# Two more raw landing slots for the down-projection weight stream, with the SBUF layout rearranged to hold them

A Trainium2 kernel in raw Bass, reviewed for correctness before it was run.

## The reference

~~~python
import math
import jax, jax.numpy as jnp
from jax import lax
import numpy as np
D_MODEL = 2048
BATCH = 1
SEQ = 256
DEPTH = 1
CHUNK = 64
EPS = 1e-6
MIX_WIDTH = D_MODEL
RET_HEAD_DIM = 128
RET_WIDTH = MIX_WIDTH // 2
RET_HEADS = RET_WIDTH // RET_HEAD_DIM
ROPE_BASE = 10000.0
SWA_HEAD_DIM = 64
SWA_WIDTH = MIX_WIDTH - RET_WIDTH
SWA_HEADS = SWA_WIDTH // SWA_HEAD_DIM
SWA_GQA_RATIO = 8
SWA_KV_HEADS = SWA_HEADS // SWA_GQA_RATIO
SWA_WINDOW = 128
WINDOW_CHUNKS = SWA_WINDOW // CHUNK
RET_COLS = 4 * RET_WIDTH
SWA_Q_COLS = SWA_HEADS * SWA_HEAD_DIM
SWA_KV_COLS = SWA_KV_HEADS * SWA_HEAD_DIM
SWA_COLS = SWA_Q_COLS + 2 * SWA_KV_COLS
IN_COLS = RET_COLS + SWA_COLS
D_FF = ((8 * D_MODEL // 3 + 255) // 256) * 256
CONV_WIDTH = 3
NEG_INF = -1e30
kernel_name = "hybrid_retention_swa_sink_convglu"
def rms_norm(x, g):
    xf = x.astype(jnp.float32)
    y = xf * lax.rsqrt(jnp.mean(xf * xf, axis=-1, keepdims=True) + EPS)
    return (y * g.astype(jnp.float32)).astype(x.dtype)
def rotary(x, pos):
    d = x.shape[-1]
    half = d // 2
    inv_freq = ROPE_BASE ** (-jnp.arange(half, dtype=jnp.float32) / half)
    ang = pos[:, None] * inv_freq[None, :]
    cos = jnp.cos(ang)[None, :, None, :]
    sin = jnp.sin(ang)[None, :, None, :]
    xf = x.astype(jnp.float32)
    x1, x2 = xf[..., :half], xf[..., half:]
    return jnp.concatenate([x1 * cos - x2 * sin, x1 * sin + x2 * cos], axis=-1).astype(x.dtype)
def retention(q, k, v, g, gn_gain):
    B, T, H, d = q.shape
    NC = T // CHUNK
    log_gamma = jnp.log1p(-jnp.exp2(-5.0 - jnp.arange(H, dtype=jnp.float32)))
    idx = jnp.arange(CHUNK, dtype=jnp.float32)
    decay_intra = jnp.exp(log_gamma[:, None, None] * jnp.abs(idx[:, None] - idx[None, :]))
    decay_q = jnp.exp((idx[:, None] + 1.0) * log_gamma[None, :])
    decay_k = jnp.exp((CHUNK - 1.0 - idx)[:, None] * log_gamma[None, :])
    decay_chunk = jnp.exp(CHUNK * log_gamma)
    qc = q.reshape(B, NC, CHUNK, H, d)
    kc = k.reshape(B, NC, CHUNK, H, d)
    vc = v.reshape(B, NC, CHUNK, H, d)
    s = jnp.einsum('bnqhd,bnkhd->bnhqk', qc, kc) * decay_intra[None, None]
    o_intra = jnp.einsum('bnhqk,bnkhe->bnqhe', s, vc)
    def step(S, inp):
        qi, ki, vi = inp
        o = jnp.einsum('bqhd,bhde->bqhe', qi, S) * decay_q[None, :, :, None]
        S = S * decay_chunk[None, :, None, None] + jnp.einsum(
            'bkhd,bkhe->bhde', ki * decay_k[None, :, :, None], vi)
        return S, o
    S0 = jnp.zeros((B, H, d, d), jnp.float32)
    xs = (jnp.moveaxis(qc, 1, 0), jnp.moveaxis(kc, 1, 0), jnp.moveaxis(vc, 1, 0))
    _, o_inter = lax.scan(step, S0, xs)
    o = (o_intra + jnp.moveaxis(o_inter, 0, 1)).astype(jnp.float32).reshape(B, T, H, d)
    mu = jnp.mean(o, axis=-1, keepdims=True)
    var = jnp.mean(jnp.square(o - mu), axis=-1, keepdims=True)
    on = ((o - mu) * lax.rsqrt(var + EPS)).reshape(B, T, H * d) * gn_gain.astype(jnp.float32)
    return (jax.nn.silu(g.astype(jnp.float32)) * on).astype(q.dtype)
def swa_sink_attention(q, k, v, sinks):
    B, T, Hq, d = q.shape
    Hkv = k.shape[2]
    G = Hq // Hkv
    NC = T // CHUNK
    W = WINDOW_CHUNKS
    qc = q.reshape(B, NC, CHUNK, Hkv, G, d)
    kc = k.reshape(B, NC, CHUNK, Hkv, d)
    vc = v.reshape(B, NC, CHUNK, Hkv, d)
    pad = ((0, 0), (W - 1, 0), (0, 0), (0, 0), (0, 0))
    kp = jnp.pad(kc, pad)
    vp = jnp.pad(vc, pad)
    kb = jnp.concatenate([kp[:, j:j + NC] for j in range(W)], axis=2)
    vb = jnp.concatenate([vp[:, j:j + NC] for j in range(W)], axis=2)
    key_chunk = jnp.arange(NC)[:, None] - (W - 1) + (jnp.arange(W * CHUNK) // CHUNK)[None, :]
    valid = key_chunk >= 0
    s = jnp.einsum('bnqhgd,bnkhd->bhgnqk', qc, kb).astype(jnp.float32) * (d ** -0.5)
    s = jnp.where(valid[None, None, None, :, None, :], s, NEG_INF)
    sink = sinks.astype(jnp.float32).reshape(Hkv, G)[None, :, :, None, None, None]
    m = jnp.maximum(jnp.max(s, axis=-1, keepdims=True), sink)
    p = jnp.exp(s - m)
    denom = jnp.sum(p, axis=-1, keepdims=True) + jnp.exp(sink - m)
    pn = (p / denom).astype(v.dtype)
    o = jnp.einsum('bhgnqk,bnkhd->bnqhgd', pn, vb)
    return o.reshape(B, T, Hq * d)
def causal_depthwise_conv(a, w, b):
    F = a.shape[-1]
    y = lax.conv_general_dilated(
        a, w.reshape(CONV_WIDTH, 1, F).astype(a.dtype),
        window_strides=(1,), padding=[(CONV_WIDTH - 1, 0)],
        dimension_numbers=('NWC', 'WIO', 'NWC'), feature_group_count=F)
    return y + b
def setup_inputs(seed: int = 0) -> dict:
    key = jax.random.key(seed)
    ks = jax.random.split(key, 13)
    f32 = jnp.float32
    nrm = lambda k, shape: jax.random.normal(k, shape, f32)
    return {
        "x": nrm(ks[0], (BATCH, SEQ, D_MODEL)),
        "ln1": 1.0 + 0.02 * nrm(ks[1], (DEPTH, D_MODEL)),
        "w_in": nrm(ks[2], (DEPTH, D_MODEL, IN_COLS)) * D_MODEL ** -0.5,
        "b_swa": 0.02 * nrm(ks[3], (DEPTH, SWA_COLS)),
        "ret_gn": 1.0 + 0.02 * nrm(ks[4], (DEPTH, RET_WIDTH)),
        "sinks": nrm(ks[5], (DEPTH, SWA_HEADS)),
        "w_out": nrm(ks[6], (DEPTH, MIX_WIDTH, D_MODEL)) * MIX_WIDTH ** -0.5,
        "ln2": 1.0 + 0.02 * nrm(ks[7], (DEPTH, D_MODEL)),
        "w_ffn_in": nrm(ks[8], (DEPTH, D_MODEL, 2 * D_FF)) * D_MODEL ** -0.5,
        "conv_w": nrm(ks[9], (DEPTH, CONV_WIDTH, D_FF)) * CONV_WIDTH ** -0.5,
        "conv_b": 0.02 * nrm(ks[10], (DEPTH, D_FF)),
        "w_ffn_out": nrm(ks[11], (DEPTH, D_FF, D_MODEL)) * D_FF ** -0.5,
        "ln_f": 1.0 + 0.02 * nrm(ks[12], (D_MODEL,)),
    }
def reference(x, ln1, w_in, b_swa, ret_gn, sinks, w_out, ln2, w_ffn_in, conv_w, conv_b, w_ffn_out, ln_f):
    B, T, _ = x.shape
    pos = jnp.arange(T, dtype=jnp.float32)
    for l in range(DEPTH):
        h = rms_norm(x, ln1[l])
        p = h @ w_in[l]
        rq, rk, rv, rg = jnp.split(p[..., :RET_COLS], 4, axis=-1)
        sp = p[..., RET_COLS:] + b_swa[l]
        sq = sp[..., :SWA_Q_COLS]
        sk = sp[..., SWA_Q_COLS:SWA_Q_COLS + SWA_KV_COLS]
        sv = sp[..., SWA_Q_COLS + SWA_KV_COLS:]
        rq = rotary(rq.reshape(B, T, RET_HEADS, RET_HEAD_DIM), pos) * (RET_HEAD_DIM ** -0.5)
        rk = rotary(rk.reshape(B, T, RET_HEADS, RET_HEAD_DIM), pos)
        rv = rv.reshape(B, T, RET_HEADS, RET_HEAD_DIM)
        r_out = retention(rq, rk, rv, rg, ret_gn[l])
        s_out = swa_sink_attention(
            sq.reshape(B, T, SWA_HEADS, SWA_HEAD_DIM),
            sk.reshape(B, T, SWA_KV_HEADS, SWA_HEAD_DIM),
            sv.reshape(B, T, SWA_KV_HEADS, SWA_HEAD_DIM),
            sinks[l])
        mix = jnp.concatenate([r_out, s_out.astype(r_out.dtype)], axis=-1)
        x = x + mix @ w_out[l]
        h = rms_norm(x, ln2[l])
        u = h @ w_ffn_in[l]
        a, b = jnp.split(u, 2, axis=-1)
        a = causal_depthwise_conv(a, conv_w[l], conv_b[l])
        x = x + (jax.nn.gelu(a, approximate=False) * b) @ w_ffn_out[l]
    return rms_norm(x, ln_f)
_drawn_inputs = setup_inputs
def setup_inputs(seed=0):
    import zlib
    import numpy as np
    out = dict(_drawn_inputs(seed))
    spreads = {}
    factors = {'ln1': 2.961,
     'b_swa': 12.85,
     'ret_gn': 6.66,
     'sinks': 64.0,
     'ln2': 10.507,
     'conv_b': 14.99,
     'ln_f': 8.467}
    for name, (base, spread) in spreads.items():
        noise = np.random.default_rng([zlib.crc32(name.encode()), seed]).standard_normal(out[name].shape)
        drawn = base * np.exp(spread * noise) if base else spread * noise
        out[name] = __import__('jax').numpy.asarray(drawn.astype(out[name].dtype))
    for name, factor in factors.items():
        out[name] = (out[name] * factor).astype(out[name].dtype)
    return out
~~~

## The kernel before

This version passed the check below.

Parts that the change does not touch are left out, as marked.

~~~python
from contextlib import ExitStack
import numpy as np
import concourse.bass as bass
from concourse import mybir
F32 = mybir.dt.float32
F32R = mybir.dt.float32r
BF16 = mybir.dt.bfloat16
I32 = mybir.dt.int32
ALU = mybir.AluOpType
ACT = mybir.ActivationFunctionType
AX_X = mybir.AxisListType.X
P = 128
D_MODEL = 2048
SEQ = 256
TOK = SEQ // P
KT = D_MODEL // P
COLS = 512
EPS = 1e-6
CHUNK = 64
RET_HEADS = 8
RET_DIM = 128
RET_WIDTH = RET_HEADS * RET_DIM
SWA_HEADS = 16
SWA_DIM = 64
SWA_KV = 2
PAIRS = SWA_HEADS // 2
SWA_Q0 = 4 * RET_WIDTH
SWA_KV0 = SWA_Q0 + SWA_HEADS * SWA_DIM
KV_COLS = 2 * SWA_KV * SWA_DIM
WINDOW = 2 * CHUNK
D_FF = 5632
GROUPS = D_FF // COLS
FT = COLS // P
BLOCKS = D_MODEL // COLS
NEG = -1e30
ROOT_MAGIC = float(0x5F3759DF)
ROOT_STEPS = 9
LAST_STEPS = 3
WARM_UP = 10
KEEP_WARM = 3
RAW = 8
SPLIT = 4
KV_TILE = 0
Q_TILE = KV_TILE + 4
HEAD_TILE = Q_TILE + 16
OUT_TILE = HEAD_TILE + 8 * RET_HEADS
FFN_TILE = OUT_TILE + 8 * BLOCKS
GROUP_TILES = 16
DOWN_TILE = FFN_TILE + GROUP_TILES * GROUPS
FFT = D_FF // P
TILES = DOWN_TILE + 2 * FFT
PAIR_RING = 3
DOWN_PAIRS = FFT // 2
LAST_PAIR = 2 * DOWN_PAIRS - 1
FIRST_SET = list(range(3, 19, 3))
SECOND_SET = list(range(4, 20, 3))
SET = len(FIRST_SET)
S_PAIRS = sorted(FIRST_SET + SECOND_SET)
S_SLOT = {pair: i for i, pair in enumerate(FIRST_SET + SECOND_SET)}
S_SUMS = 8
STAGE_USES = (11, 11, 1, 1)
OUT_STAGED = [(0, 4), (1, 4), (0, 7), (1, 7)]
X_ADDS = 6
X_OUT_AT = (21, 43)
GAIN_AT = 18
C_LN1 = 0
C_LN2 = C_LN1 + KT
C_GN = C_LN2 + KT
C_QB = C_GN + RET_HEADS
C_CB = C_QB + PAIRS
C_W01 = C_CB + D_FF // P
C_W2 = C_W01 + 2 * (D_FF // P)
N_COLS = C_W2 + D_FF // P
COL_SETS = [(C_LN1, C_LN2), (C_LN2, C_W01), (C_W01, C_W2), (C_W2, N_COLS)]
OUT_ROWS = [(0, 1), (2, 3), (4, 5), (8, 9), (10, 12), (13, 14), (6, 11), (7, 15)]
OUT_NEEDS = [6, 6, 6, 6, 6, 6, 7, 8]
Y_PARTS0 = [slice(0, 1024), slice(1024, 2048)]
Y_PARTS1 = [slice(0, 512), slice(512, 1280), slice(1280, 2048)]
LAST_BANKS = [(2, 0), (3, 0), (2, 1), (3, 1)]
OUT_ORDER = ([(0, t) for t in range(7)] + [(1, t) for t in range(7)] + [(0, 7), (1, 7)]
             + [(b, t) for b in (2, 3) for t in range(8)])
TURN_AFTER = {17: 0, 19: 1, 26: 2}
def is_seven(pair):
    return pair % DOWN_PAIRS in S_SLOT
def sevens_before(pair):
    return sum(is_seven(p) for p in range(pair))
def kept_index(sweep, p):
    return 2 * SET * (p in SECOND_SET) + SET * sweep + (FIRST_SET if p in FIRST_SET else SECOND_SET).index(p)
def raw_use(pair):
    return 2 * (pair + sevens_before(pair))
def is_head_tile(n):
    return HEAD_TILE <= n < OUT_TILE
def landed_value(n):
    return 16 * sum(2 if is_head_tile(m) else 1 for m in range(n % RAW, n + 1, RAW))
def down_raw_plan():
    slots_of, landed, owner, count = {}, {}, {}, {}
    for slot in range(RAW):
        count[slot] = landed_value(DOWN_TILE - RAW + (slot - DOWN_TILE) % RAW)
    for pair in range(2 * DOWN_PAIRS):
        use = raw_use(pair)
        first = (DOWN_TILE + use) % RAW
        slots_of[pair] = first
        count[first] += 32 if is_seven(pair) else 16
        count[first + 1] += 16
        landed[pair] = [count[first], count[first + 1], 0]
        owner[use] = owner[use + 1] = ("blocks", pair)
        if is_seven(pair):
            sums = (first + 2) % RAW
            owner[use + 2] = owner[use + 3] = ("sums", pair)
            count[sums] += 16
            landed[pair][2] = count[sums]
    return slots_of, landed, owner
PAIR_SLOT, PAIR_LANDED, RAW_OWNER = down_raw_plan()
def sum_slot(pair):
    return (PAIR_SLOT[pair] + 2) % RAW
def build(nc, x, ln1, w_in, b_swa, ret_gn, sinks, w_out, ln2, w_ffn_in, conv_w, conv_b, w_ffn_out,
          ln_f, ident_in, rope_in, mask_in, decay_in, y, kept_sums):
    x_v = x.rearrange("b (t p) d -> (b p) t d", p=P)
    y_v = y.rearrange("b (t p) d -> (b p) t d", p=P)
    w_in_v = w_in.rearrange("l (t p) n -> (l p) t n", p=P)
    w_head_v = w_in[:, :, 0:SWA_Q0].rearrange("l (t p) (g n) -> (l p) t g n", p=P, g=4)
    w_out_v = w_out.rearrange("l (t p) n -> (l p) t n", p=P)
    w_ffn_in_v = w_ffn_in.rearrange("l (t p) n -> (l p) t n", p=P)
    w_ffn_out_v = w_ffn_out.rearrange("l (t p) n -> (l p) t n", p=P)
    b_swa_row = b_swa.rearrange("l n -> (l n)")
    with ExitStack() as ctx:
        def sb(name, shape, dt=F32, scope=ctx):
            return scope.enter_context(nc.sbuf_tensor(name, shape, dt))
        def sem(name):
            return ctx.enter_context(nc.semaphore(name))
        ident = sb("ident", [P, P])
        cols = sb("cols", [P, N_COLS])
        sumsq = sb("sumsq", [P, TOK, BLOCKS])
# ... lines 134 to 175 left out
        q_t = s1("q_t", [P, PAIRS, SEQ])
        q_now = s1("q_now", [P, 2, SEQ])
        probs = s1("probs", [P, 2, TOK * WINDOW])
        p_t = s1("p_t", [P, 2, 2, P])
        row_max = s1("row_max", [P, 4])
        neg_max = s1("neg_max", [P, 4])
        sink_in = s1("sink_in", [P, 4])
        sink_e = s1("sink_e", [P, 4])
        p_sum = s1("p_sum", [P, 4])
        denom = s1("denom", [P, 4])
        r_denom = s1("r_denom", [P, 4])
        q_rstd_row = s1("q_rstd_row", [P, SEQ])
        x_squares = proj[:].rearrange("p a t g n -> p (a t g n)")
        part1.close()
        w_hi_third = sb("w_hi_third", [P, 2, 2 * COLS], F32R)
        w_lo_third = sb("w_lo_third", [P, 2, 2 * COLS], F32R)
        t_hi = sb("t_hi", [P, 3, COLS], F32R)
        t_lo = sb("t_lo", [P, 3, COLS], F32R)
        last_squares = sb("last_squares", [P, 2, SEQ])
        under_h = sb("under_h", [P, COLS])
        over_g = ctx.enter_context(ExitStack())
        y_tok = sb("y_tok", [P, TOK, D_MODEL], scope=over_g)
        lnf_row = sb("lnf_row", [P, D_MODEL], scope=over_g)
        over_g.close()
        g_tok = sb("g_tok", [P, FFT, SEQ])
        over_sums = ctx.enter_context(ExitStack())
        t_hi_second = sb("t_hi_second", [P, 3, COLS], F32R, over_sums)
        u_sum = sb("u_sum", [P, COLS], scope=over_sums)
        over_sums.close()
        sums = sb("sums", [P, FT, SEQ])
        conv = sb("conv", [P, FT, SEQ])
        over_parts = ctx.enter_context(ExitStack())
        stage = sb("stage", [P, len(STAGE_USES), 5, COLS], scope=over_parts)
        over_parts.close()
        g_hi = sb("g_hi", [P, 2, 8, P], F32R)
        g_lo = sb("g_lo", [P, 2, 8, P], F32R)
        g_hi_third = sb("g_hi_third", [P, 8, P], F32R)
        g_lo_third = sb("g_lo_third", [P, 8, P], F32R)
        t_lo_second = sb("t_lo_second", [P, 3, COLS], F32R)
        g_sums = sb("g_sums", [P, len(S_PAIRS), 3, P])
        rstd_row = sb("rstd_row", [P, SEQ])
        def pair_hi(r):
            return (w_hi[:, 0:2, :], w_hi[:, 2:4, :], w_hi_third[:])[r % PAIR_RING]
        def pair_lo(r):
            return (w_lo[:, 0:2, :], w_lo[:, 2:4, :], w_lo_third[:])[r % PAIR_RING]
        def pair_raw(r):
            n = PAIR_SLOT[r]
            return raw[:, n:n + 2, :]
        def sum_raw(r):
            n = sum_slot(r)
            return raw[:, n:n + 2, :].rearrange("p a n -> p (a n)")[:, 0:3 * COLS].rearrange("p (a n) -> p a n", a=3)
        def sum_hi(r):
            return (t_hi, t_hi_second)[sevens_before(r) % 2][:]
        def sum_lo(r):
            return (t_lo, t_lo_second)[sevens_before(r) % 2][:]
        def part_hi(r):
            return (g_hi[:, 0], g_hi[:, 1], g_hi_third[:])[r % PAIR_RING]
        def part_lo(r):
            return (g_lo[:, 0], g_lo[:, 1], g_lo_third[:])[r % PAIR_RING]
        def g_pair(r):
            kt = 2 * (r % DOWN_PAIRS)
            return g_tok[:, kt:kt + 2, :].rearrange("p k (t n) -> p (k t) n", t=TOK)
        rstd_wide = proj[:, 1].rearrange("p t g n -> p (t g n)")[:, 0:TOK * P].rearrange("p (t n) -> p t n", t=TOK)
        squares = proj[:, 0].rearrange("p t g n -> p (t g n)")[:, 0:COLS].rearrange("p (a n) -> p a n", a=2)
        acc0, acc1, bank_s, bank_tr = (ctx.enter_context(nc.psum_tensor(name, [P, 2, COLS], F32))
                                       for name in ("acc0", "acc1", "bank_s", "bank_tr"))
        acc = [[pair[:, t, :] for t in range(TOK)] for pair in (acc0, acc1)]
        bank_s0, bank_s1, bank_t, bank_r = bank_s[:, 0, :], bank_s[:, 1, :], bank_tr[:, 0, :], bank_tr[:, 1, :]
        turn_banks = [bank_s0, bank_s1, bank_t, bank_r]
        a_banks, b_banks = (acc0, bank_s), (acc1, bank_tr)
        raw_landed = [sem(f"raw_landed{r}") for r in range(RAW)]
        hi_ready = sem("hi_ready")
        lo_ready = sem("lo_ready")
        tile_used = sem("tile_used")
        x_first_landed = sem("x_first_landed")
        kv_first_landed = sem("kv_first_landed")
        half_hi_ready = sem("half_hi_ready")
        half_lo_ready = sem("half_lo_ready")
        x_landed = [sem(f"x_landed{c}") for c in range(BLOCKS)]
        ln1_landed = sem("ln1_landed")
        ident_landed = sem("ident_landed")
        rows_landed = sem("rows_landed")
        bias_landed = sem("bias_landed")
        sink_landed = sem("sink_landed")
        rope_landed = sem("rope_landed")
        mask_landed = sem("mask_landed")
        decay_landed = sem("decay_landed")
        lnf_landed = sem("lnf_landed")
        shift_landed = sem("shift_landed")
# ... lines 265 to 356 left out
        def _(sp):
            def free_raw(n):
                if not isinstance(n, int) or n >= RAW:
                    sp.wait_ge(lo_ready, n - RAW + 1)
            def load(n, slot, source):
                free_raw(n)
                sp.dma_start(raw[:, slot, :].rearrange("p (t n) -> p t n", n=source.shape[-1]),
                             source).then_inc(raw_landed[slot], 16)
            def load_head(n, slot, head, k):
                free_raw(n)
                for q in range(2):
                    sp.dma_start(raw[:, slot, q * COLS:(q + 1) * COLS].rearrange("p (g n) -> p g n", g=4),
                                 w_head_v[:, 2 * k + q, :, bass.ds(head * RET_DIM, RET_DIM)]
                                 ).then_inc(raw_landed[slot], 16)
            def load_kv(n):
                load(n, n % RAW, w_in_v[:, 4 * n:4 * n + 4, SWA_KV0:SWA_KV0 + KV_COLS])
            def load_q(n):
                b, k = divmod(n - Q_TILE, 8)
                load(n, n % RAW, w_in_v[:, 2 * k:2 * k + 2, SWA_Q0 + b * COLS:SWA_Q0 + (b + 1) * COLS])
            def load_out(n):
                b, t = OUT_ORDER[n - OUT_TILE]
                r0, r1 = OUT_ROWS[t]
                load(n, n % RAW, w_out_v[:, r0:r1 + 1:r1 - r0, b * COLS:(b + 1) * COLS])
            def load_up(n, slot, k, first_col):
                load(n, slot, w_ffn_in_v[:, 2 * k:2 * k + 2, bass.ds(first_col, COLS)])
            def raw_free(use):
                before = use - RAW
                if before < 0:
                    sp.wait_ge(lo_ready, DOWN_TILE + before + 1)
                    return
                what, pair = RAW_OWNER[before]
                if what == "blocks":
                    sp.wait_ge(lo_ready, DOWN_TILE + 2 * pair + 2)
                else:
                    sp.wait_ge(t_lo_ready, sevens_before(pair) + 1)
            def load_pair(r):
                sweep, p = divmod(r, DOWN_PAIRS)
                use, first = raw_use(r), PAIR_SLOT[r]
                c0 = 2 * sweep * COLS
                for half in range(2):
                    slot = first + half
                    raw_free(use + half)
                    if is_seven(r) and half == 0:
                        kept = kept_sums[kept_index(sweep, p)]
                        sp.dma_start(raw[:, slot, 0:COLS], w_ffn_out_v[:, 2 * p, c0:c0 + COLS]
                                     ).then_inc(raw_landed[slot], 16)
                        sp.dma_start(raw[:, slot, COLS:2 * COLS], kept[:, 0:COLS]).then_inc(raw_landed[slot], 16)
                    else:
                        sp.dma_start(raw[:, slot, :], w_ffn_out_v[:, 2 * p + half, c0:c0 + 2 * COLS]
                                     ).then_inc(raw_landed[slot], 16)
                if is_seven(r):
                    slot = sum_slot(r)
                    raw_free(use + 2)
                    raw_free(use + 3)
                    sp.dma_start(sum_raw(r), kept[:, COLS:4 * COLS].rearrange("p (a n) -> p a n", a=3)
                                 ).then_inc(raw_landed[slot], 16)
            def stage_load(j, sweep, kt):
                sp.dma_start(stage[:, j, 0:4, :].rearrange("p (k c) n -> p k (c n)", k=2),
                             w_ffn_out_v[:, bass.ds(kt, 2), 2 * sweep * COLS:2 * (sweep + 1) * COLS]
                             ).then_inc(stage_landed[j], 16)
            def stage_store(j, f, use, index):
                sp.wait_ge(stage_summed[j], f * 4 + 4 * (use + 1))
                sp.dma_start(kept_sums[bass.ds(f + index, 1)].rearrange("o p n -> p (o n)"),
                             stage[:, j, 1:5, :].rearrange("p c n -> p (c n)")).then_inc(stage_stored[j], 16)
            def load_half(half, x_sem, kv_sem):
                own, w = slice(half * SEQ, (half + 1) * SEQ), slice(half * COLS, (half + 1) * COLS)
                sp.dma_start(x_res[:, :, own], x_v[:, :, own]).then_inc(x_sem, 16)
                sp.dma_start(raw[:, 0, w].rearrange("p (t n) -> p t n", n=KV_COLS),
                             w_in_v[:, 2 * half:2 * half + 2, SWA_KV0:SWA_KV0 + KV_COLS]).then_inc(kv_sem, 16)
            load_half(0, x_first_landed, kv_first_landed)
            load_half(1, x_landed[0], raw_landed[0])
            for c in range(1, BLOCKS):
                own = slice(c * COLS, (c + 1) * COLS)
                sp.dma_start(x_res[:, :, own], x_v[:, :, own]).then_inc(x_landed[c], 16)
                load_kv(KV_TILE + c)
            for n in range(Q_TILE, RAW):
# ... lines 433 to 457 left out
            for k in range(GROUP_TILES):
                n = FFN_TILE + k
                load_up(n, n % RAW, k % 8, k // 8 * D_FF)
                store_out_staged(n)
            def staged_group(f, group, use, p):
                for j in range(2):
                    sp.wait_ge(stage_stored[j], f * 16 + 16 * use)
                    stage_load(j, j, f * 6 + 2 * p)
                for k in range(GROUP_TILES):
# ... lines 467 to 483 left out
            for t, part, ready, count in ((0, Y_PARTS0[0], y_by_act, 1), (0, Y_PARTS0[1], y_by_act, 2),
                                          (1, Y_PARTS1[0], y_by_dve, 1), (1, Y_PARTS1[1], y_by_dve, 2)):
                sp.wait_ge(ready, count)
                sp.dma_start(y_v[:, t, part], y_tok[:, t, part]).then_inc(y_stored, 16)
            sp.wait_ge(y_stored, 5 * 16)
        @block.tensor
        def _(pe):
            mm, turn = nc.tensor.matmul, nc.tensor.transpose
            def three_pass(out, lhs_hi, lhs_lo, rhs_hi, rhs_lo, first, last):
                mm(out, lhs_hi, rhs_hi, start=first, stop=False, skip_group_check=True)
                mm(out, lhs_hi, rhs_lo, start=False, stop=False, skip_group_check=True)
                return mm(out, lhs_lo, rhs_hi, start=False, stop=last, skip_group_check=True)
            def half_tile(t, slot, banks, act_hi, act_lo, row_blocks, first, last):
                width = 2 * COLS // len(row_blocks)
                for q, kt in enumerate(row_blocks):
# ... lines 499 to 502 left out
                return ins
            def tile(n, slot, banks, act_hi, act_lo, row_blocks, first, last):
                pe.wait_ge(lo_ready, n + 1)
                half_tile(0, slot, banks, act_hi, act_lo, row_blocks, first, last)
                half_tile(1, slot, banks, act_hi, act_lo, row_blocks, first, last).then_inc(tile_used, 1)
            def x_turn(g, before):
                if g >= 4:
                    pe.wait_ge(h_lo_ready, before + g - 3)
                for q in range(2):
                    for t in range(TOK):
# ... lines 513 to 522 left out
            def kv_half(m, half):
                if half == 0:
                    pe.wait_ge(half_lo_ready, m + 1)
                else:
                    pe.wait_ge(lo_ready, m + 1)
                pe.wait_ge(h_lo_ready, 2 * m + half + 1)
                for t in range(TOK):
# ... lines 530 to 562 left out
            pe.wait_ge(cols_ready, 2)
            def up_tile(n, slot, banks, k):
                def whole(last):
                    for q in range(2):
# ... lines 567 to 571 left out
                def rest():
# ... lines 573 to 576 left out
                    return ins
                pe.wait_ge(lo_ready, n + 1)
                if k % 2 == 0:
                    whole(False)
# ... lines 581 to 716 left out
            def eight_products(r, banks, first=False, last=False):
                pe.wait_ge(g_lo_ready, r + 1)
                for half in range(2):
# ... lines 720 to 723 left out
                    ins.then_inc(tile_used, 1)
            def seven_products(r, banks, others, first, last):
                hi_g, lo_g, hi_b, lo_b = part_hi(r), part_lo(r), pair_hi(r), pair_lo(r)
                left, right = slice(0, COLS), slice(COLS, 2 * COLS)
                def product(out, block, rhs_hi, rhs_lo, starts, stops):
                    return three_pass(out, hi_g[:, block, :], lo_g[:, block, :], rhs_hi, rhs_lo, starts, stops)
                pe.wait_ge(g_lo_ready, r + 1)
                pe.wait_ge(lo_ready, DOWN_TILE + 2 * r + 2)
                product(others[0][:, 0, :], 0, hi_b[:, 0, left], lo_b[:, 0, left], first, last)
                product(banks[0][:, 0, :], 2, hi_b[:, 1, left], lo_b[:, 1, left], False, False)
# ... lines 734 to 738 left out
                product(others[1][:, 0, :], 4, hi_t[:, 1, :], lo_t[:, 1, :], first, last)
                product(banks[0][:, 1, :], 3, hi_t[:, 0, :], lo_t[:, 0, :], False, False).then_inc(tile_used, 2)
            def down_pair(r, banks, others):
                p = r % DOWN_PAIRS
# ... lines 743 to 773 left out
            for c, m in ((0, 84), (0, 85), (0, 86), (1, 84), (1, 85), (1, 86), (0, 87), (1, 87)):
                if c == 0:
                    pe.wait_ge(lo_ready, DOWN_TILE + 2 * (m // 2) + 2)
                    pe.wait_ge(g_lo_ready, m // 2 + 1)
                ins = down_part(m // 2, m % 2, 0, c, b_banks, False, m == 87)
# ... lines 779 to 785 left out
        def _(act):
            run = nc.scalar.activation
            def hi(n, turn=0, tiles=0, landings=0):
                if n >= TILES:
                    return
                act.wait_ge(raw_landed[n % RAW], turn * landings + landed_value(n))
                if n >= SPLIT:
                    act.wait_ge(tile_used, turn * tiles + (n - SPLIT + 1))
                run(w_hi[:, n % SPLIT, :], raw[:, n % RAW, :], ACT.Copy).then_inc(hi_ready, 1)
            def hi_half(m, half):
                if half == 0 and m == 0:
                    act.wait_ge(kv_first_landed, 16)
                else:
                    act.wait_ge(raw_landed[m], 16)
                own = slice(half * COLS, (half + 1) * COLS)
                run(w_hi[:, m, own], raw[:, m, own], ACT.Copy).then_inc((half_hi_ready, hi_ready)[half], 1)
            def turned_hi(g, column, count):
                act.wait_ge(h_turned, count)
                for q in range(2):
                    kt = 2 * g + q
# ... lines 806 to 824 left out
            for t in range(TOK):
                hi(SPLIT + 1 + t)
                if t:
                    act.wait_ge(sumsq_ready, t)
                run(x_squares, x_res[:, t, :], ACT.Square, accum_out=sumsq[:, t, 0:1]).then_inc(sumsq_ready, 1)
            for n in range(SPLIT + 1 + TOK, Q_TILE + 12):
                hi(n)
# ... lines 832 to 846 left out
            def tanh_gate(s, j):
                act.wait_ge(head_in_sbuf, s * TOK + TOK)
                run(gate_t[:], proj[:, j, :, 3, :], ACT.Tanh, scale=0.5).then_inc(gate_t_ready, 1)
            def exp_scores(s):
                act.wait_ge(sink_in_ready, s + 1)
                for c in range(4):
                    b, a = divmod(c, 2)
                    keys = slice(b * WINDOW, (b + 1) * WINDOW)
                    run(probs[:, a, keys], probs[:, a, keys], ACT.Exp, bias=neg_max[:, c:c + 1],
                        accum_out=p_sum[:, c:c + 1]).then_inc(probs_ready, 1)
                run(sink_e[:], sink_in[:], ACT.Exp).then_inc(probs_ready, 1)
            def norm_probs(s):
                act.wait_ge(r_denom_ready, s + 1)
# ... lines 860 to 864 left out
            def qk_out(s):
                act.wait_ge(qk_turned, s + 1)
                run(qk_t[:], bank_t[:].rearrange("p (w n) -> p w n", w=2), ACT.Copy).then_inc(qk_t_ready, 1)
            def probs_out(s):
                act.wait_ge(probs_turned, s + 1)
                run(p_t[:], bank_s0[:].rearrange("p (a b n) -> p a b n", a=2, b=2), ACT.Copy).then_inc(p_t_ready, 1)
            def mix_out(s, pair):
                act.wait_ge(swa_done, s + 1)
# ... lines 873 to 891 left out
                if not last:
                    act.wait_ge(ret_done, s + 1)
                    to_sbuf(1 - j, s * 8 + (HEAD_TILE + 15), head_in_sbuf)
                mix_out(s, pair)
            ahead = HEAD_TILE + 8 + SPLIT
            with act.Fori(0, RET_HEADS // 2 - 1) as i:
                for j in range(2):
                    attention_step(i * 2 + j, j, i + 4 * j, lambda k: hi(ahead + 8 * j + k, i, 16, 64), False)
            for s in (RET_HEADS - 2, RET_HEADS - 1):
                attention_step(s, s % 2, s // 2 + 4 * (s % 2), lambda k: hi(ahead + 8 * s + k), s == RET_HEADS - 1)
            def square_sum(b, t, added, count, before):
                act.wait_ge(added, count)
                act.wait_ge(sumsq_ready, before)
                run(squares, x_res[:, t, b * COLS:(b + 1) * COLS].rearrange("p (a n) -> p a n", a=2),
                    ACT.Square, accum_out=sumsq[:, t, b:b + 1]).then_inc(sumsq_ready, 1)
            def last_square_sum(c, t, i):
                act.wait_ge(ffn_added, i + 1)
                act.wait_ge(sumsq_ready, TOK + TOK * BLOCKS + i)
                run(last_squares[:], x_res[:, t, c * COLS:(c + 1) * COLS].rearrange("p (a n) -> p a n", a=2),
                    ACT.Square, accum_out=sumsq[:, t, c:c + 1]).then_inc(sumsq_ready, 1)
            def turned_block(b):
                for g in (2 * b, 2 * b + 1):
                    turned_hi(g, C_LN2, KT // 2 + g + 1)
            for n in range(OUT_TILE + 8, FFN_TILE):
                hi(n + SPLIT)
                b, t = OUT_ORDER[n - OUT_TILE]
                if n - OUT_TILE in TURN_AFTER:
                    turned_block(TURN_AFTER[n - OUT_TILE])
                if t == 7:
                    for t in range(TOK):
                        square_sum(b, t, out_added, TOK * b + t + 1, TOK + TOK * b + t)
            def half_copy(banks, group, half, ready):
                own = slice(2 * half, 2 * half + 2)
                if half == 0 and banks is a_banks:
                    act.wait_ge(g_ready, group * 2)
                run(sums[:, own, :], banks[half][:, :, SEQ:2 * SEQ], ACT.Copy).then_inc(ready, 1)
            def tap2(group, half):
                act.wait_ge(a_norm_ready, group * 2 + (half + 1))
# ... lines 930 to 939 left out
            def g_round(r):
                if r >= PAIR_RING:
                    act.wait_ge(tile_used, DOWN_TILE + 2 * (r - PAIR_RING + 1))
                if r == 0:
                    for j, uses in enumerate(STAGE_USES):
# ... lines 945 to 951 left out
            def hi_pair(r):
                for half in range(2):
                    act.wait_ge(raw_landed[PAIR_SLOT[r] + half], PAIR_LANDED[r][half])
                act.wait_ge(tile_used, DOWN_TILE + 2 * max(0, r - PAIR_RING + 1))
                run(pair_hi(r), pair_raw(r), ACT.Copy).then_inc(hi_ready, 2)
                if is_seven(r):
                    before = [p for p in range(r) if is_seven(p)]
                    if len(before) > 1:
                        act.wait_ge(tile_used, DOWN_TILE + 2 * (before[-2] + 1))
                    act.wait_ge(raw_landed[sum_slot(r)], PAIR_LANDED[r][2])
                    run(sum_hi(r), sum_raw(r), ACT.Copy).then_inc(t_hi_ready, 1)
            def b_copies(group, tiles_before):
                act.wait_ge(tile_used, tiles_before)
                for half in range(2):
                    half_copy(b_banks, group, half, b_copied)
            def up_group(group, n, turn, last=False):
                for k in range(GROUP_TILES):
                    if k == 0:
# ... lines 970 to 998 left out
            for r in range(2, LAST_PAIR + 1):
                g_round(r)
                hi_pair(r)
                if r in X_OUT_AT:
                    sweep = r // DOWN_PAIRS
                    others = (b_banks, a_banks)[sweep]
                    act.wait_ge(tile_used, DOWN_TILE + 2 * (sweep * DOWN_PAIRS + S_PAIRS[-1] + 1))
                    run(u_sum[:], others[0][:, 0, :], ACT.Copy).then_inc(u_ready, 1)
                if r == DOWN_PAIRS + 2:
                    for t in range(2 * TOK):
                        last_square_sum(t // TOK, t % TOK, t)
                    act.wait_ge(rstd_ready, 2)
                    run(root_y[:, 0:1], rstd[:, 0:1], ACT.Sqrt)
            def mean_root(t, count):
                act.wait_ge(rest_ready, 2 * t + 1)
                act.wait_ge(sumsq_ready, count)
                run(root_y[:, t:t + 1], sumsq[:, t, BLOCKS - 1:BLOCKS], ACT.Sqrt, scale=1.0 / D_MODEL,
                    bias=sq_sum[:, t:t + 1]).then_inc(mean_root_ready, 1)
            def scale_out(t, part):
                run(y_tok[:, t, part], y_tok[:, t, part], ACT.Copy, scale=rstd[:, t:t + 1]).then_inc(y_by_act, 1)
            for i, (c, t) in enumerate(LAST_BANKS):
                last_square_sum(c, t, 2 * TOK + i)
# ... lines 1021 to 1033 left out
        def _(dve):
            tt, ts, stt = nc.vector.tensor_tensor, nc.vector.tensor_scalar, nc.vector.scalar_tensor_tensor
            def lo(n, turn=0, tiles=0):
# ... lines 1037 to 1039 left out
                tt(w_lo[:, n % SPLIT, :], raw[:, n % RAW, :], w_hi[:, n % SPLIT, :].bitcast(F32),
                   ALU.subtract).then_inc(lo_ready, 1)
            def lo_half(m, half):
                dve.wait_ge((half_hi_ready, hi_ready)[half], m + 1)
                own = slice(half * COLS, (half + 1) * COLS)
                tt(w_lo[:, m, own], raw[:, m, own], w_hi[:, m, own].bitcast(F32),
                   ALU.subtract).then_inc((half_lo_ready, lo_ready)[half], 1)
            def turned_lo(g, column, count):
                dve.wait_ge(h_hi_ready, count)
                for q in range(2):
                    kt = 2 * g + q
# ... lines 1051 to 1054 left out
            def inverse_root(call, value, out, last_done, own=slice(0, TOK)):
# ... lines 1056 to 1070 left out
                stt(out=out, in0=product, scalar=1.5, in1=guess, op0=ALU.add, op1=ALU.mult).then_inc(last_done, 1)
            def last_inverse_rms(t, count):
                own = slice(t, t + 1)
                guess, less_half, product = root_y[:, own], root_h[:, own], root_t[:, own]
                steps = (RET_HEADS + 2) * ROOT_STEPS + t * LAST_STEPS
                dve.wait_ge(rest_ready, 2 * t + 2)
                dve.wait_ge(sumsq_ready, count)
                ts(less_half, sumsq[:, t, BLOCKS - 1:BLOCKS], -0.5 / D_MODEL, meansq[:, own], ALU.mult, ALU.add
                   ).then_inc(root_step, 1)
# ... lines 1080 to 1374 left out
            def lo_pair(r):
                dve.wait_ge(hi_ready, DOWN_TILE + 2 * r + 2)
                tt(pair_lo(r), pair_raw(r), pair_hi(r).bitcast(F32), ALU.subtract).then_inc(lo_ready, 2)
                if is_seven(r):
                    dve.wait_ge(t_hi_ready, sevens_before(r) + 1)
                    tt(sum_lo(r), sum_raw(r), sum_hi(r).bitcast(F32), ALU.subtract).then_inc(t_lo_ready, 1)
            def others_out(sweep):
# ... lines 1382 to 1387 left out
                def wide(ap):
                    return ap.unsqueeze(1).broadcast_to([P, 2, COLS])
                dve.wait_ge(tile_used, DOWN_TILE + 2 * (sweep * DOWN_PAIRS + S_PAIRS[-1] + 1))
                dve.wait_ge(u_ready, sweep + 1)
                tt(u_sum[:], u_sum[:], x_2, ALU.add).then_inc(x_added, 1)
                tt(y11, y11, x_0, ALU.add).then_inc(x_added, 1)
                dve.wait_ge(x_added, done + 1)
                tt(y_2, y_2, wide(u_sum[:]), ALU.add).then_inc(x_added, 1)
                tt(y21, y21, u_sum[:], ALU.add).then_inc(x_added, 1)
                dve.wait_ge(x_added, done + 3)
                tt(y_2, y_2, wide(x_1), ALU.add).then_inc(x_added, 1)
                dve.wait_ge(x_added, done + 5)
                tt(y2_, y2_, wide(x_3), ALU.add).then_inc(x_added, 1)
            def rest_of_mean(t, before):
                own = slice(t, t + 1)
                dve.wait_ge(sumsq_ready, before)
                nc.vector.reduce_sum(sq_sum[:, own], sumsq[:, own, 0:BLOCKS - 1], AX_X).then_inc(sq_sum_ready, 1)
                dve.wait_ge(sq_sum_ready, 2 + t)
# ... lines 1406 to 1408 left out
            def add_out(c, t, banks):
                own = x_res[:, t, c * COLS:(c + 1) * COLS]
                tt(own, own, banks[c % 2][:, t, :], ALU.add).then_inc(ffn_added, 1)
            def times_gain(c, t, count):
                own = slice(c * COLS, (c + 1) * COLS)
                dve.wait_ge(ffn_added, count)
                tt(y_tok[:, t, own], x_res[:, t, own], lnf_row[:, own], ALU.mult).then_inc(scaled, 1)
            for r in range(2, LAST_PAIR + 1):
                g_rest(r)
# ... lines 1418 to 1420 left out
                if r == DOWN_PAIRS + 1:
                    dve.wait_ge(tile_used, DOWN_TILE + FFT)
                    dve.wait_ge(x_added, X_ADDS)
                    for i in range(2 * TOK):
# ... lines 1425 to 1444 left out
        def _(pool):
# ... lines 1446 to 1497 left out
            pool.wait_ge(ffn_added, TOK * BLOCKS)
            nc.gpsimd.tensor_tensor(y_tok[:, t, own], x_res[:, t, own], lnf_row[:, own], ALU.mult).then_inc(scaled, 1)
def tables():
    half = RET_DIM // 2
    freq = 10000.0 ** (-np.arange(half, dtype=np.float64) / half)
    angle = (np.arange(SEQ)[:, None] * freq[None, :]).reshape(TOK, P, half).transpose(1, 0, 2)
    cos, sin = np.cos(angle), np.sin(angle)
    rope = np.stack([np.concatenate([cos, cos], -1), np.concatenate([-sin, sin], -1)], 2)
    query, key = np.arange(SEQ)[:, None] // CHUNK, np.arange(SEQ)[None, :] // CHUNK
    seen = (key <= query) & (key >= query - 1)
    mask = np.where(seen, 0.0, NEG)
    late = [mask[c * CHUNK:(c + 1) * CHUNK, (c - 1) * CHUNK:(c + 1) * CHUNK] for c in (2, 3)]
    mask = np.concatenate([mask[0:P, 0:P], np.concatenate(late, 0)], 1)
    log_gamma = np.log1p(-np.exp2(-5.0 - np.arange(RET_HEADS)))
    k, q = np.arange(P)[:, None], np.arange(SEQ)[None, :]
    visible = q // CHUNK >= k // CHUNK
    decay = np.exp(log_gamma[:, None, None] * np.abs(q - k)) * visible * RET_DIM ** -0.5
    return (np.eye(P, dtype=np.float32), rope.astype(np.float32), mask.astype(np.float32),
            np.ascontiguousarray(decay.transpose(1, 0, 2)).astype(np.float32))
_INS = ["x", "ln1", "w_in", "b_swa", "ret_gn", "sinks", "w_out", "ln2", "w_ffn_in", "conv_w", "conv_b",
        "w_ffn_out", "ln_f"]
def kernel(**inputs):
    import concourse.bacc as bacc
    from concourse.bass_utils import run_bass_kernel_spmd
    nc = bacc.Bacc("TRN2", target_bir_lowering=False, num_devices=1, dynamic_dma_scratch_size=8192)
    arrays = {f"in_{name}": np.ascontiguousarray(inputs[name]) for name in _INS}
    for name, table in zip(("ident", "rope", "mask", "decay"), tables()):
        arrays[f"table_{name}"] = table
    args = [nc.dram_tensor(name, a.shape, mybir.dt.from_np(a.dtype), kind="ExternalInput").ap()
            for name, a in arrays.items()]
    out = nc.dram_tensor("out_y", (1, SEQ, D_MODEL), F32, kind="ExternalOutput").ap()
    kept_sums = nc.dram_tensor("kept_sums", (2 * len(S_PAIRS), P, 4 * COLS), F32, kind="Internal").ap()
    build(nc, *args, out, kept_sums)
    result = run_bass_kernel_spmd(nc, [arrays], core_ids=[0])
    return result.results[0]["out_y"]
~~~

## The change

The down projection streams its weight blocks and kept sums through a ring of eight raw slots. This version adds a two-slot tensor, `raw_extra`, so the ring has ten slots in that phase and the sync queue can run further ahead. `down_slot` maps each use to a slot, and the landing counts, free-slot waits and views follow the new order. Space comes from sharing `last_squares` with `u_sum`, putting `g_hi_third` where `last_squares` and the `under_h` pad were, and halving the DMA scratch.

~~~diff
--- before.py
+++ after.py
@@ -38,8 +38,10 @@
 LAST_STEPS = 3
 WARM_UP = 10
 KEEP_WARM = 3
 RAW = 8
+EXTRA = 2
+DOWN_RAW = RAW + EXTRA
 SPLIT = 4
 KV_TILE = 0
 Q_TILE = KV_TILE + 4
 HEAD_TILE = Q_TILE + 16
@@ -91,29 +93,32 @@
 def is_head_tile(n):
     return HEAD_TILE <= n < OUT_TILE
 def landed_value(n):
     return 16 * sum(2 if is_head_tile(m) else 1 for m in range(n % RAW, n + 1, RAW))
+def down_slot(use):
+    first = DOWN_TILE % RAW
+    order = [*range(first, RAW), *range(RAW, DOWN_RAW), *range(first)]
+    return order[use % DOWN_RAW]
 def down_raw_plan():
-    slots_of, landed, owner, count = {}, {}, {}, {}
-    for slot in range(RAW):
-        count[slot] = landed_value(DOWN_TILE - RAW + (slot - DOWN_TILE) % RAW)
+    slots_of, landed, owner = {}, {}, {}
+    count = [landed_value(DOWN_TILE - RAW + (slot - DOWN_TILE) % RAW) for slot in range(RAW)] + [0] * EXTRA
     for pair in range(2 * DOWN_PAIRS):
         use = raw_use(pair)
-        first = (DOWN_TILE + use) % RAW
+        first = down_slot(use)
         slots_of[pair] = first
         count[first] += 32 if is_seven(pair) else 16
         count[first + 1] += 16
         landed[pair] = [count[first], count[first + 1], 0]
         owner[use] = owner[use + 1] = ("blocks", pair)
         if is_seven(pair):
-            sums = (first + 2) % RAW
+            sums = down_slot(use + 2)
             owner[use + 2] = owner[use + 3] = ("sums", pair)
             count[sums] += 16
             landed[pair][2] = count[sums]
     return slots_of, landed, owner
 PAIR_SLOT, PAIR_LANDED, RAW_OWNER = down_raw_plan()
 def sum_slot(pair):
-    return (PAIR_SLOT[pair] + 2) % RAW
+    return down_slot(raw_use(pair) + 2)
 def build(nc, x, ln1, w_in, b_swa, ret_gn, sinks, w_out, ln2, w_ffn_in, conv_w, conv_b, w_ffn_out,
           ln_f, ident_in, rope_in, mask_in, decay_in, y, kept_sums):
     x_v = x.rearrange("b (t p) d -> (b p) t d", p=P)
     y_v = y.rearrange("b (t p) d -> (b p) t d", p=P)
@@ -190,10 +195,9 @@
         w_hi_third = sb("w_hi_third", [P, 2, 2 * COLS], F32R)
         w_lo_third = sb("w_lo_third", [P, 2, 2 * COLS], F32R)
         t_hi = sb("t_hi", [P, 3, COLS], F32R)
         t_lo = sb("t_lo", [P, 3, COLS], F32R)
-        last_squares = sb("last_squares", [P, 2, SEQ])
-        under_h = sb("under_h", [P, COLS])
+        g_hi_third = sb("g_hi_third", [P, 8, P], F32R)
         over_g = ctx.enter_context(ExitStack())
         y_tok = sb("y_tok", [P, TOK, D_MODEL], scope=over_g)
         lnf_row = sb("lnf_row", [P, D_MODEL], scope=over_g)
         over_g.close()
@@ -201,30 +205,31 @@
         over_sums = ctx.enter_context(ExitStack())
         t_hi_second = sb("t_hi_second", [P, 3, COLS], F32R, over_sums)
         u_sum = sb("u_sum", [P, COLS], scope=over_sums)
         over_sums.close()
+        last_squares = u_sum[:].rearrange("p (a n) -> p a n", a=2)
         sums = sb("sums", [P, FT, SEQ])
         conv = sb("conv", [P, FT, SEQ])
         over_parts = ctx.enter_context(ExitStack())
         stage = sb("stage", [P, len(STAGE_USES), 5, COLS], scope=over_parts)
         over_parts.close()
+        raw_extra = sb("raw_extra", [P, EXTRA, 2 * COLS])
         g_hi = sb("g_hi", [P, 2, 8, P], F32R)
         g_lo = sb("g_lo", [P, 2, 8, P], F32R)
-        g_hi_third = sb("g_hi_third", [P, 8, P], F32R)
         g_lo_third = sb("g_lo_third", [P, 8, P], F32R)
         t_lo_second = sb("t_lo_second", [P, 3, COLS], F32R)
         g_sums = sb("g_sums", [P, len(S_PAIRS), 3, P])
         rstd_row = sb("rstd_row", [P, SEQ])
         def pair_hi(r):
             return (w_hi[:, 0:2, :], w_hi[:, 2:4, :], w_hi_third[:])[r % PAIR_RING]
         def pair_lo(r):
             return (w_lo[:, 0:2, :], w_lo[:, 2:4, :], w_lo_third[:])[r % PAIR_RING]
+        def raw_pair(slot):
+            return raw[:, slot:slot + 2, :] if slot < RAW else raw_extra[:, slot - RAW:slot - RAW + 2, :]
         def pair_raw(r):
-            n = PAIR_SLOT[r]
-            return raw[:, n:n + 2, :]
+            return raw_pair(PAIR_SLOT[r])
         def sum_raw(r):
-            n = sum_slot(r)
-            return raw[:, n:n + 2, :].rearrange("p a n -> p (a n)")[:, 0:3 * COLS].rearrange("p (a n) -> p a n", a=3)
+            return raw_pair(sum_slot(r)).rearrange("p a n -> p (a n)")[:, 0:3 * COLS].rearrange("p (a n) -> p a n", a=3)
         def sum_hi(r):
             return (t_hi, t_hi_second)[sevens_before(r) % 2][:]
         def sum_lo(r):
             return (t_lo, t_lo_second)[sevens_before(r) % 2][:]
@@ -242,9 +247,9 @@
         acc = [[pair[:, t, :] for t in range(TOK)] for pair in (acc0, acc1)]
         bank_s0, bank_s1, bank_t, bank_r = bank_s[:, 0, :], bank_s[:, 1, :], bank_tr[:, 0, :], bank_tr[:, 1, :]
         turn_banks = [bank_s0, bank_s1, bank_t, bank_r]
         a_banks, b_banks = (acc0, bank_s), (acc1, bank_tr)
-        raw_landed = [sem(f"raw_landed{r}") for r in range(RAW)]
+        raw_landed = [sem(f"raw_landed{r}") for r in range(DOWN_RAW)]
         hi_ready = sem("hi_ready")
         lo_ready = sem("lo_ready")
         tile_used = sem("tile_used")
         x_first_landed = sem("x_first_landed")
@@ -379,11 +384,13 @@
                 load(n, n % RAW, w_out_v[:, r0:r1 + 1:r1 - r0, b * COLS:(b + 1) * COLS])
             def load_up(n, slot, k, first_col):
                 load(n, slot, w_ffn_in_v[:, 2 * k:2 * k + 2, bass.ds(first_col, COLS)])
             def raw_free(use):
-                before = use - RAW
+                before = use - DOWN_RAW
                 if before < 0:
-                    sp.wait_ge(lo_ready, DOWN_TILE + before + 1)
+                    slot = down_slot(use)
+                    if slot < RAW:
+                        sp.wait_ge(lo_ready, DOWN_TILE - RAW + (slot - DOWN_TILE) % RAW + 1)
                     return
                 what, pair = RAW_OWNER[before]
                 if what == "blocks":
                     sp.wait_ge(lo_ready, DOWN_TILE + 2 * pair + 2)
@@ -397,13 +404,13 @@
                     slot = first + half
                     raw_free(use + half)
                     if is_seven(r) and half == 0:
                         kept = kept_sums[kept_index(sweep, p)]
-                        sp.dma_start(raw[:, slot, 0:COLS], w_ffn_out_v[:, 2 * p, c0:c0 + COLS]
+                        sp.dma_start(pair_raw(r)[:, half, 0:COLS], w_ffn_out_v[:, 2 * p, c0:c0 + COLS]
                                      ).then_inc(raw_landed[slot], 16)
-                        sp.dma_start(raw[:, slot, COLS:2 * COLS], kept[:, 0:COLS]).then_inc(raw_landed[slot], 16)
+                        sp.dma_start(pair_raw(r)[:, half, COLS:2 * COLS], kept[:, 0:COLS]).then_inc(raw_landed[slot], 16)
                     else:
-                        sp.dma_start(raw[:, slot, :], w_ffn_out_v[:, 2 * p + half, c0:c0 + 2 * COLS]
+                        sp.dma_start(pair_raw(r)[:, half, :], w_ffn_out_v[:, 2 * p + half, c0:c0 + 2 * COLS]
                                      ).then_inc(raw_landed[slot], 16)
                 if is_seven(r):
                     slot = sum_slot(r)
                     raw_free(use + 2)
@@ -906,9 +913,9 @@
                     ACT.Square, accum_out=sumsq[:, t, b:b + 1]).then_inc(sumsq_ready, 1)
             def last_square_sum(c, t, i):
                 act.wait_ge(ffn_added, i + 1)
                 act.wait_ge(sumsq_ready, TOK + TOK * BLOCKS + i)
-                run(last_squares[:], x_res[:, t, c * COLS:(c + 1) * COLS].rearrange("p (a n) -> p a n", a=2),
+                run(last_squares, x_res[:, t, c * COLS:(c + 1) * COLS].rearrange("p (a n) -> p a n", a=2),
                     ACT.Square, accum_out=sumsq[:, t, c:c + 1]).then_inc(sumsq_ready, 1)
             def turned_block(b):
                 for g in (2 * b, 2 * b + 1):
                     turned_hi(g, C_LN2, KT // 2 + g + 1)
@@ -1518,9 +1525,9 @@
         "w_ffn_out", "ln_f"]
 def kernel(**inputs):
     import concourse.bacc as bacc
     from concourse.bass_utils import run_bass_kernel_spmd
-    nc = bacc.Bacc("TRN2", target_bir_lowering=False, num_devices=1, dynamic_dma_scratch_size=8192)
+    nc = bacc.Bacc("TRN2", target_bir_lowering=False, num_devices=1, dynamic_dma_scratch_size=4096)
     arrays = {f"in_{name}": np.ascontiguousarray(inputs[name]) for name in _INS}
     for name, table in zip(("ident", "rope", "mask", "decay"), tables()):
         arrays[f"table_{name}"] = table
     args = [nc.dram_tensor(name, a.shape, mybir.dt.from_np(a.dtype), kind="ExternalInput").ap()
~~~

## The check

The check is the build for the chip, then a run in the instruction-level simulator with its race detector on. The run must end, and the outputs must be finite and agree with the reference within bounds. The ways it can end:

A. it passes
B. a data race: two accesses to the same memory (SBUF, PSUM or DRAM) that nothing orders, a PSUM bank conflict among them
C. a semaphore race: a wait that different increments can meet, or an increment or clear that is not ordered with a wait and can change what the wait sees
D. deadlock or hang: instructions wait on each other for ever, whether the build finds the cycle, the simulator stops, or the run times out
E. NaN or inf turns up in an output or on the way
F. wrong values: finite, but they differ from the reference by more than the check allows
G. a read of memory that was never written or still holds another tile's data, or an access out of bounds
H. the build refuses the kernel: no space, an operand or instruction that the hardware rules do not allow, or a check of the builder such as low-precision accumulation
I. the chip stops the program with an error

## The review, before the run

**Space.** `raw_extra` costs 8 KiB per partition. `g_hi_third` (4 KiB) takes exactly the place of `last_squares` plus `under_h` (2 + 2 KiB). `y_tok`, `g_tok`, `sums`, `conv` and `stage` therefore keep their addresses relative to the start of the stack. The top of the stack rises by 4 KiB and the scratch falls by 4 KiB, so it should fit. Whether a Pool-queue DMA needs more than 4096 bytes of scratch is not visible.

**Ring arithmetic.** `DOWN_TILE` is 292 and 292 % 8 = 4, so the slot order is 4,5,6,7,8,9,0,1,2,3. Uses start on even numbers, so every pair is contiguous and never straddles `raw` and `raw_extra`.
- First use of slot 4 waits for `lo_ready` 285, slot 7 for 288, slot 0 for 289 and slot 3 for 292. Each is the last tile that held that slot.
- Use 10 looks up `RAW_OWNER[0]` and waits for pair 0. `RAW_OWNER` has no holes.
- Landing counts start at 0 for the extra slots, and a seven-product pair adds 32 on its first slot. Both match the DMAs in `load_pair`.
- Every wait points at an earlier use, so no cycle appears.

**`last_squares` over `u_sum`.** ACT writes `u_sum` at r = 21 and DVE reads it in `others_out(0)`. The square sums at r = 24 wait for `ffn_added`. DVE raises that only after `dve.wait_ge(x_added, X_ADDS)`, so the reads are over. At r = 43 the `tile_used` wait chains back through later ACT copies. The final squares wait for `ffn_added` 5 and up, raised after `others_out(1)`. This is safe.

**`g_hi_third` over the last 4 KiB of the 32 KiB that appears to hold h.** Its first write is in `g_round(2)`. ACT has already waited for `tile_used` ≥ `DOWN_TILE`, so PE has finished with h. This is safe if pairs 0 and 1 come first, as the loop from 2 implies.

**`raw_extra` over `stage`.** This deserves the least trust. `raw_extra` is the first allocation after `over_parts.close()`, so it begins where `stage` begins. Each stage slot is 5 × 512 × 4 = 10 KiB, so `raw_extra` covers bytes 0 to 8 KiB of stage slot 0. `stage_store` reads `stage[:, j, 1:5, :]`, which for j = 0 is bytes 2 to 10 KiB. They overlap by 6 KiB.

Stage slot 0 is used 11 times, once for the out-staged work and once in each of ten FFN groups, so its last store belongs to the last group. That store is asynchronous on the sync queue. The first load into `raw_extra` is pair 2 (uses 4 and 5, slots 8 and 9). `raw_free` gives those uses `before` < 0 and then tests `if slot < RAW:`. For slots 8 and 9 it issues no wait.

Pair 1's last wait is `lo_ready` ≥ 288, which concerns up-projection tiles and says nothing of `stage_stored[0]` reaching 176. The visible sync-engine wait on `stage_stored`, in `staged_group`, covers only the store before each reload. The visible full wait over `STAGE_USES` is on ACT, in `g_round(0)`. It protected the old tenants (`g_hi`, `g_lo`), which compute engines wrote after it.

Pair 4's first use reaches that wait through `lo_ready` ≥ `DOWN_TILE` + 2 if `g_round(0)` precedes the high parts of pair 0, but pair 2 is issued earlier. The DMA page of the Trainium skill says that two DMAs on the same queue are not ordered in their effects; only the completion semaphore orders them. Queue order therefore may not close the gap.

A full `stage_stored` wait in the unseen sync-engine lines before the pair loads would close it. `load_pair` has none. Placing `raw_extra` past stage's 40 KiB would have avoided the question.

**The rest.** `g_hi`, `g_lo`, `g_lo_third` and `t_lo_second` move within the stage area but are written after the ACT wait. `g_sums` now meets only stage slot 3, used once. `rstd_row` stays above `stage`. Numerics are unchanged.

Chances: A 36, B 51, C 2, D 2, E 1, F 2, G 1, H 4, I 1.

Forecast: B

## The result

The version failed with a data race.

~~~text
RaceCondition: Single-core race (core 0)
WRITE(t_hi_second) without proper synchronization with prior op READ(sums) which is DVE instruction #940, but this WRITE is only synchronized with DVE instructions through #938.
Prior Instruction I-6873 : DVE TensorTensor wait:S[gate_ready2]>=21 out=[dt.float32@g_tok_set+10240:[[11264, 128], [1, 512]]] in=[dt.float32@sums_set:[[1024, 128], [1, 512]], dt.float32@conv_set:[[1024, 128], [1, 512]]] op=AluOpType.mult  update:S[g_ready]++1
Current Instruction I-5318 : ACT Activation wait:S[raw_landed6]>=736 out=[dt.float32r@t_hi_second_set:[[1536, 128], [1, 1536]]] in=[dt.float32@raw_set+6144:[[8192, 128], [1, 1536]], 0, 1, 0] func=ActivationFunctionType.Copy  update:S[t_hi_ready]++1
~~~

## The repair

A later version passed the same check. Against the failing version:

~~~diff
--- before.py
+++ after.py
@@ -959,18 +959,20 @@
             def hi_pair(r):
                 for half in range(2):
                     act.wait_ge(raw_landed[PAIR_SLOT[r] + half], PAIR_LANDED[r][half])
                 act.wait_ge(tile_used, DOWN_TILE + 2 * max(0, r - PAIR_RING + 1))
                 run(pair_hi(r), pair_raw(r), ACT.Copy).then_inc(hi_ready, 2)
                 if is_seven(r):
                     before = [p for p in range(r) if is_seven(p)]
                     if len(before) > 1:
                         act.wait_ge(tile_used, DOWN_TILE + 2 * (before[-2] + 1))
+                    if len(before) == 1:
+                        act.wait_ge(g_ready, 2 * GROUPS)
                     act.wait_ge(raw_landed[sum_slot(r)], PAIR_LANDED[r][2])
                     run(sum_hi(r), sum_raw(r), ACT.Copy).then_inc(t_hi_ready, 1)
             def b_copies(group, tiles_before):
                 act.wait_ge(tile_used, tiles_before)
                 for half in range(2):
                     half_copy(b_banks, group, half, b_copied)
             def up_group(group, n, turn, last=False):
                 for k in range(GROUP_TILES):
                     if k == 0:
~~~

## Why

**The overlap.** `t_hi_second` (3 × 512 × 4 bytes, 6 KiB) is allocated in `over_sums`. That scope closes just before `sums` and `conv` (4 KiB each) are allocated, so `t_hi_second` lies over all of `sums` and the first half of `conv`. The change did not touch this overlay.

**The two instructions.** The write is the sums copy of pair 4.
- Pairs 3 and 4 are the first two sevens, so `sevens_before(4) % 2` is 1 and `sum_hi(4)` is `t_hi_second`.
- Pair 4 has `raw_use` 10, and its sums take uses 12 and 13, which are slots 6 and 7.
- Slot 6 enters the phase at `landed_value(286)` = 16 × (36 + 8) = 704. Pair 1 adds 16 and pair 4's sums add 16, giving the 736 in the message.

The read is a DVE multiply of `sums` by `conv` into `g_tok` at element 10240 = 40 × 256. That is the first half of the last group (group 10), which fits `gate_ready2` ≥ 21.

**What ordered them before.** In `hi_pair(4)`, `before` is `[3]`, so `if len(before) > 1:` adds no wait. None of the waits printed there names the DVE read of `sums`. The order came indirectly through the landing.
- With eight slots, use 12 gave `before` = 4, owned by pair 2. The sync engine waited for `lo_ready` ≥ 292 + 4 + 2 = 298 before loading the sums.
- That value needs `lo_pair(2)`, whose call is left out but by the loop's bounds belongs to DVE's loop from r = 2, after the groups. The landing therefore implied that the last multiplies were done.

**What the change did.** `before = use - DOWN_RAW` with `DOWN_RAW` = 10 gives `before` = 2, owned by pair 1, so the wait is only `lo_ready` ≥ 296. The raw slot really is free then, so the ring itself is correct. But the low parts of pairs 0 and 1 are not made in that loop. The tool finds ACT ordered only through DVE #938, while the read is #940, so `lo_ready` 296 must be reached before that multiply. The other wait, `tile_used` ≥ 292 + 4, asks for the PE work on the 292 tiles before this phase and for the products of pairs 0 and 1. Neither wait covers #940.

**The repair.** `if len(before) == 1:` selects pair 4 alone, the first write of `t_hi_second`. `act.wait_ge(g_ready, 2 * GROUPS)` asks for 22. The reported read increments `g_ready`, and `half_copy` waits for `group * 2`, so there are two increments per group over 11 groups. Waiting for all 22 covers both halves of the last group. It is a real semaphore order between the last reader and the first writer, so it cures the fault. The ten-slot ring, the smaller scratch and the moved tensors all stay. Pair 3 needs no such wait because it writes the separate `t_hi`; later sevens have the `tile_used` wait.

**What has nothing to do with it.** The moves of `g_hi_third` and `last_squares`, the landing counts and `raw_extra` over `stage` are unchanged by the repair, and the repaired version passes. The new ACT wait does not hold the sync engine's load of pair 2, so it cannot be what orders `raw_extra` against the stores from `stage`.

**Not settled.** The evidence does not say which instruction #938 is, nor what orders `stage` against `raw_extra`.

## On a chip

Potentially yes: if ACT arrived before DVE's multiply, it would overwrite `sums` and the first half of `conv`, and the last group's `g_tok` would be wrong. The big-picture page of the Trainium skill says the engines run in parallel and that unsynchronised access to the same memory is a real hazard. How often the timing would lose on a chip is not shown.

## The review in hindsight

The letter was right, but the cause was not the one named. The review rested its forecast on `raw_extra` over `stage`; the repair leaves that overlap alone and passes, so no race there is shown.

The real fault was passed over at two points. First, "`y_tok`, `g_tok`, `sums`, `conv` and `stage` therefore keep their addresses" is right relative to the start of the stack, but the review did not go on to ask whether what ordered those overlays had moved. Second, "Use 10 looks up `RAW_OWNER[0]` and waits for pair 0" is also right, but the new waits were checked for slot reuse and the review records no comparison with the old ones.

The review examined `u_sum` but not `t_hi_second`, its neighbour in the same `over_sums` scope. The printed `hi_pair` shows that the second seven writes `t_hi_second` with no wait that names the last reader of `sums`. Working use 12 through both versions gives `lo_ready` 298 before and 296 after, that is, pair 2 against pair 1. With DVE's loop starting at r = 2, that difference points to the lost order, though the lines that make the low parts of pairs 0 and 1 are left out.

## What to carry to other kernels

When a ring gets deeper, its free-slot waits can move to earlier events. List what each old wait also ordered by accident, and compare the old and new threshold for every use, not only whether the slot is free. For each buffer laid over another, find the wait, or the chain of waits, that joins the old tenant's last accesses (reads and writes, on every engine and DMA) to the new tenant's first writer. A first-use exception such as `if len(before) > 1:` is one place to look for a missing wait.
